# A change to a kernel

A Trainium2 kernel in raw Bass. Each change is traced through the code before it is run; then its result is given, and at the end why.

## The inputs

From the reference program:

~~~python
D_MODEL = 2048
BATCH = 1
SEQ = 256
DEPTH = 2
DEC_BATCH = 8
DEC_SEQ = 8
PAST_LEN = 2048
PAGE_SIZE = 128
N_MIXERS = 2
N_POOL_LAYERS = (DEPTH + 1) // 2
N_MLSTM_LAYERS = DEPTH // 2
POOL_WINDOWS = (2, 4, 8, 16)
N_POOL_GROUPS = len(POOL_WINDOWS)
POOL_GROUP_DIM = D_MODEL // N_POOL_GROUPS
POOL_BUF = max(POOL_WINDOWS) - 1
MLSTM_HEADS = 4
QK_DIM = D_MODEL // 2
V_DIM = D_MODEL
QK_HEAD_DIM = QK_DIM // MLSTM_HEADS
V_HEAD_DIM = V_DIM // MLSTM_HEADS
MLSTM_IN_DIM = 2 * QK_DIM + 2 * V_DIM + 2 * MLSTM_HEADS
CHUNK = 64
GATE_CAP = 15.0
D_FF = 4 * D_MODEL
EPS = 1e-6
kernel_name = "hybrid_pool_mlstm_decoder_step"
_drawn_inputs = setup_inputs
def setup_inputs(seed: int = 0) -> dict:
    key = jax.random.key(seed)
    ks = jax.random.split(key, 20)
    nrm = jax.random.normal
    f32 = jnp.float32
    b_i = 0.1 * nrm(ks[10], (N_MLSTM_LAYERS, MLSTM_HEADS), f32)
    b_f = jnp.linspace(3.0, 6.0, MLSTM_HEADS, dtype=f32)[None, :] + 0.1 * nrm(ks[11], (N_MLSTM_LAYERS, MLSTM_HEADS), f32)
    return {
        "x_prompt": nrm(ks[0], (BATCH, SEQ, D_MODEL), f32),
        "x_sample": nrm(ks[1], (DEC_BATCH, DEC_SEQ, D_MODEL), f32),
        "state_pool": nrm(ks[2], (N_POOL_LAYERS, DEC_BATCH, POOL_BUF, D_MODEL), f32),
        "state_mlstm_C": 0.05 * nrm(ks[3], (N_MLSTM_LAYERS, DEC_BATCH, MLSTM_HEADS, QK_HEAD_DIM, V_HEAD_DIM), f32),
        "state_mlstm_n": 0.1 * nrm(ks[4], (N_MLSTM_LAYERS, DEC_BATCH, MLSTM_HEADS, QK_HEAD_DIM), f32),
        "state_mlstm_m": nrm(ks[5], (N_MLSTM_LAYERS, DEC_BATCH, MLSTM_HEADS), f32),
        "norm_mix": 1.0 + 0.02 * nrm(ks[6], (DEPTH, D_MODEL), f32),
        "norm_ffn": 1.0 + 0.02 * nrm(ks[7], (DEPTH, D_MODEL), f32),
        "norm_final": 1.0 + 0.02 * nrm(ks[8], (D_MODEL,), f32),
        "pool_w": nrm(ks[9], (N_POOL_LAYERS, N_POOL_GROUPS, POOL_GROUP_DIM, POOL_GROUP_DIM), f32) * POOL_GROUP_DIM ** -0.5,
        "pool_scale": 1.0 + 0.02 * nrm(ks[12], (N_POOL_LAYERS, D_MODEL), f32),
        "mlstm_w_in": nrm(ks[13], (N_MLSTM_LAYERS, D_MODEL, MLSTM_IN_DIM), f32) * D_MODEL ** -0.5,
        "mlstm_b_gate": jnp.concatenate([b_i, b_f], axis=-1),
        "mlstm_head_norm": 1.0 + 0.02 * nrm(ks[14], (N_MLSTM_LAYERS, V_DIM), f32),
        "mlstm_w_out": nrm(ks[15], (N_MLSTM_LAYERS, V_DIM, D_MODEL), f32) * V_DIM ** -0.5,
        "ffn_w_up": nrm(ks[16], (DEPTH, D_MODEL, D_FF), f32) * D_MODEL ** -0.5,
        "ffn_w_down": nrm(ks[17], (DEPTH, D_FF, D_MODEL), f32) * D_FF ** -0.5,
    }
def setup_inputs(seed=0):
    import zlib
    import numpy as np
    out = dict(_drawn_inputs(seed))
    spreads = {}
    factors = {}
    for name, (base, spread) in spreads.items():
        noise = np.random.default_rng([zlib.crc32(name.encode()), seed]).standard_normal(out[name].shape)
        drawn = base * np.exp(spread * noise) if base else spread * noise
        out[name] = __import__('jax').numpy.asarray(drawn.astype(out[name].dtype))
    for name, factor in factors.items():
        out[name] = (out[name] * factor).astype(out[name].dtype)
    return out
~~~

## The kernel

This version passes the check below. Parts that the changes do not touch are left out, as marked.

~~~python
from contextlib import ExitStack
import numpy as np
import concourse.bass as bass
from concourse import mybir
F32 = mybir.dt.float32
F32R = mybir.dt.float32r
ACT = mybir.ActivationFunctionType
ALU = mybir.AluOpType
P = 128
D = 2048
KT = D // P
TP, NSEQ, TS = 256, 8, 8
NS = NSEQ * TS
T = TP + NS
TT = 3
ROWS = (P, P, NS)
EPS = 1e-6
RING = 4
CK = 2
NC = 512
MT = NC // P
CH = KT // CK
LEAD = 3
GROUPS = 4
PAD = 15
B0, B1, BS, BP = 0, P + 16, 2 * P + 16, 2 * P + 16 + NS
B_ALL = BP + NS
HEADS, DK, DV = 4, 256, 512
QSCALE = DK ** -0.5
CAP = 15.0
NEG = -1e30
GP = 32
D_FF = 4 * D
SLICES = D_FF // D
V_MIX, V_FFN, V_FIN, V_SCALE, V_HEAD, V_ALL = 0, 32, 64, 80, 96, 112
S_FFN0, S_QKV, S_O, S_OUT, S_FFN1, S_END = 0, 32, 40, 44, 48, 80
R_NEGM, R_E, R_WI, R_DEC, R_WK, R_ALL = 0, T, 2 * T, 2 * T + NS, 2 * T + NS + 16, 3 * T + NS + 16
BC = T + NS + 16
def chunk_no(s, c):
    return s * CH + (2 * GROUPS + c)
def used(s, c):
    return s * (CH + MT - 1) + (5 * GROUPS + (c + 1 if c < CH - 1 else CH + MT - 1))
def tile_done(s, m):
    return s * (CH + MT - 1) + (5 * GROUPS + CH + m)
def pool_used(g, c):
    return 5 * g + (1 if c == 0 else 5)
def pool_tile(g, m):
    return 5 * g + 2 + m
def used_before(s, c):
    if c >= RING:
        return used(s, c - RING)
    if isinstance(s, int) and s == 0:
        return pool_used((RING + c) // 2, c % 2)
    return used(s - 1, c + CH - RING)
def tiles_out(s, m):
    return s * MT + (MT * GROUPS + m + 1)
def fill_list():
    prep = lambda h: [("turn", h, t) for t in range(TT)] + [("rows", h, 0), ("score", h, 0)]
    out = [("cols", 0, 0)] + prep(0)
    for h in range(HEADS):
        out += [("num", h, 0), ("updp", h, 0)]
        pieces = prep(h + 1) if h + 1 < HEADS else []
        for b in range(NSEQ):
            if 1 <= b <= len(pieces):
                out.append(pieces[b - 1])
            out.append(("upd", h, b))
    return out
FILL = {f: n + 1 for n, f in enumerate(fill_list())}
ACT_FILL = {f: n + 1 for n, f in enumerate([f for f in fill_list() if f[0] in ("turn", "rows", "updp")])}
X3_USES = {u: n + 1 for n, u in enumerate(["den0", "n0", "den1", "n1", "ms0", "den2", "n2", "ms1", "den3", "n3", "ms2", "ms3"])}
def item(b):
    return 0 if b == "prompt" else b + 1
def c_slot(b):
    return item(b) % 3
def c_loads(h, b):
    return (3 if c_slot(b) else 2) * h + b // 3 + 1
def c_stores(h, b):
    return 3 * h + item(b) // 3 + 1
WARM = (6, 4, 9)
ACT_HALVES = ((0, 0), (0, 1), (2, 0))
DVE_HALVES = ((1, 0), (1, 1), (2, 1))
def bc(ap, shape):
    return ap.unsqueeze(1).broadcast_to(shape)
def build(nc, A, O):
    with ExitStack() as ctx:
        def sb(name, shape, dt=F32, where=ctx):
            return where.enter_context(nc.sbuf_tensor(name, shape, dt))
        def head_rows(name, shape, where=ctx):
            full = sb(name, [GP + HEADS] + shape, F32, where)
            return full[GP:GP + HEADS, :] if len(shape) == 1 else full[GP:GP + HEADS, :, :]
        def sem(name):
            return ctx.enter_context(nc.semaphore(name))
        hT = sb("hT", [P, KT, T])
        w_raw = sb("w_raw", [P, RING, CK, NC])
        w_hi = sb("w_hi", [P, RING, CK, NC], F32R)
        w_lo = sb("w_lo", [P, RING, CK, NC], F32R)
        ident = sb("ident", [P, P])
        ones = sb("ones", [P, P])
        causal = sb("causal", [P, P])
        causal_s = sb("causal_s", [P, NS])
        seqmask = sb("seqmask", [P, TT, 1 + NSEQ])
        fold = sb("fold", [P, NS])
        vecs = sb("vecs", [P, V_ALL])
        Rb = sb("Rb", [P, T])
        rv = sb("rv", [P, T])
        acc = sb("acc", [P, T])
        sqt = sb("sqt", [P, T])
        xcol = sb("xcol", [P, 4])
        rcol = sb("rcol", [P, 4])
        bgate = head_rows("bgate", [2])
# ... lines 111 to 128 left out
            vrow = sb("vrow", [P, P], F32, r)
# ... lines 130 to 146 left out
        with ExitStack() as r:
# ... lines 148 to 155 left out
            ST = sb("ST", [P, 512], F32, r)
            EW = sb("EW", [P, T + NS], F32, r)
# ... lines 158 to 172 left out
        G = ctx.enter_context(nc.psum_tensor("G", [P, MT, 512], F32))
        X = [ctx.enter_context(nc.psum_tensor(f"X{i}", [P, 512], F32)) for i in range(4)]
        x_in = [sem(f"x_in{t}") for t in range(TT)]
        state_in = [sem(f"state_in{i}") for i in range(2)]
        gain_in = [sem(f"gain_in{i}") for i in range(2)]
        vecs_in = sem("vecs_in")
# ... lines 179 to 185 left out
        consts = sem("consts")
        w_hi_ok = sem("w_hi_ok")
        w_lo_ok = sem("w_lo_ok")
        gemm = sem("gemm")
        evicted = sem("evicted")
# ... lines 191 to 204 left out
        vec_turned = sem("vec_turned")
        vecs_ok = sem("vecs_ok")
# ... lines 207 to 269 left out
        def vec(n):
            return vecs[:, n:n + 1]
        def tok(t):
            return slice(t * P, t * P + ROWS[t])
        def state_no(h, b):
            return NSEQ * h + b
        def head_block(h):
            return 4 * h
        def z_block(h):
            return 0 if h < 3 else 12
        def sq_block(h):
            return 4 if h < 3 else 8
        def att(h):
            return qkv[:, KT + 4 * h:KT + 4 * h + 4, :]
        def seqs(row, a=0):
            return row[:, a + TP:a + T].rearrange("h (b t) -> h b t", t=TS)
        def scan(eng, link, op):
            for n in range(8):
                w, a, b = 1 << n, scan_p[n % 2], scan_p[1 - n % 2]
                link(eng.tensor_tensor(b[:, P:], a[:, P:], a[:, P - w:P + TP - w], op))
            for n in range(3):
                w, a, b = 1 << n, scan_s[n % 2], scan_s[1 - n % 2]
                link(eng.tensor_tensor(b[:, :, 4:], a[:, :, 4:], a[:, :, 4 - w:4 + TS - w], op))
        block = ctx.enter_context(nc.Block())
        @block.sync
        def _(sp):
            state = A["state_pool"][0].rearrange("b r d -> (b r) d")
            parts = (slice(0, NC), slice(NC, D))
            for t in range(TT):
                src = A["x_prompt"][0, t * P:(t + 1) * P, :] if t < 2 else A["x_sample"].rearrange("b t d -> (b t) d")
                if t == 2:
                    sp.dma_start(gain[:, parts[0]], A["norm_mix"][0:1, parts[0]].broadcast_to([P, NC])).then_inc(gain_in[0], 16)
                sp.dma_start(xrow[0:ROWS[t], t, :], src).then_inc(x_in[t], 16)
            sp.dma_start(srow[0:NSEQ * PAD, parts[0]], state[:, parts[0]]).then_inc(state_in[0], 16)
            sp.dma_start(gain[:, parts[1]], A["norm_mix"][0:1, parts[1]].broadcast_to([P, D - NC])).then_inc(gain_in[1], 16)
            sp.dma_start(srow[0:NSEQ * PAD, parts[1]], state[:, parts[1]]).then_inc(state_in[1], 16)
            for name, at in (("norm_mix", V_MIX), ("norm_ffn", V_FFN), ("norm_final", V_FIN),
                             ("pool_scale", V_SCALE), ("mlstm_head_norm", V_HEAD)):
                src = A[name]
                src = src.rearrange("(k p) -> k p", p=P) if len(src.shape) == 1 else src.rearrange("l (k p) -> (l k) p", p=P)
                sp.dma_start(vrow[at:at + src.shape[0], :], src).then_inc(vecs_in, 16)
            def load(s, c, src):
                sp.wait_ge(w_lo_ok, chunk_no(s, c) - RING + 1)
                sp.dma_start(w_raw[:, c % RING], src).then_inc(w_in[c % RING], 16)
            def state_load(h, b):
                if b > 1:
                    sp.wait_ge(c_out[c_slot(b)], 16 * (c_stores(h, b) - 1))
                elif h:
                    sp.wait_ge(c_out[c_slot(b)], 16 * c_stores(h - 1, b + 6))
                sp.dma_start(cst[:, c_slot(b)], c_dram[b, h]).then_inc(c_in[c_slot(b)], 16)
            def state_store(h, b):
                if b == "prompt":
                    sp.wait_ge(drained, FILL["updp", h, 0])
                    sp.wait_ge(drained_a, ACT_FILL["updp", h, 0])
                    sp.dma_start(c_new_p[h], cst[:, 0]).then_inc(c_out[0], 16)
                else:
                    sp.wait_ge(drained, FILL["upd", h, b])
                    sp.dma_start(c_new[b, h], cst[:, c_slot(b)]).then_inc(c_out[c_slot(b)], 16)
            for g in range(GROUPS):
# ... lines 329 to 333 left out
                if g == 2:
                    sp.wait_ge(u_ok, TT * GROUPS)
                    sp.dma_start(O["pool_prompt"][0, 0], u[P - PAD:P, 1, :]).then_inc(pool_out, 16)
                    for b in range(NSEQ):
                        sp.dma_start(O["pool_sample"][0, b, PAD - TS:, :], u[b * TS:(b + 1) * TS, 2, :]).then_inc(pool_out, 16)
                    sp.dma_start(O["pool_sample"][0, :, 0:PAD - TS, :], A["state_pool"][0, :, TS:PAD, :]).then_inc(pool_out, 16)
            def ffn(layer, s0):
                with sp.Fori(0, SLICES) as sl:
                    with sp.Fori(0, MT) as j:
                        for c in range(CH):
                            load(s0 + sl * 8 + j, c, w_up[layer][c][:, :, bass.ds(sl * D + j * NC, NC)])
                    with sp.Fori(0, MT) as j:
                        for c in range(CH):
                            load(s0 + 4 + sl * 8 + j, c, w_down[layer][sl, c][:, :, bass.ds(j * NC, NC)])
# ... lines 348 to 388 left out
        def _(pool):
            n_chain = [0]
            def link(ins):
                n_chain[0] += 1
                ins.then_inc(pool_c, 1)
                pool.wait_ge(pool_c, n_chain[0])
            def select(ap, pattern, cm, base=0, op=ALU.is_ge, fill=0.0):
                link(pool.affine_select(out=ap, in_=ap, compare_op=op, fill=fill, base=base, pattern=pattern,
                                        channel_multiplier=cm))
            link(pool.memset(rcol[:, :], 1.0))
            link(pool.memset(ident[:, :], 0.0))
            pool.affine_select(out=ident[:, :], in_=ident[:, :], compare_op=ALU.not_equal, fill=1.0, base=0,
                               pattern=[[-1, P]], channel_multiplier=1).then_inc(consts, 1)
            pool.wait_ge(consts, 1)
            for g in range(GROUPS):
                w = 2 << g
# ... lines 405 to 435 left out
            def squares(j, base, tiles=KT):
                if j:
                    pool.wait_ge(r_inv, 2 * j)
                link(pool.memset(acc[:, :], 0.0))
                for k in range(tiles):
                    pool.wait_ge(evicted, base + k + 1)
                    pool.tensor_tensor(sqt[:, :], hT[:, k, :], hT[:, k, :], ALU.mult).then_inc(sq_ok, 1)
                    pool.wait_ge(sq_ok, KT * j + k + 1)
                    pool.tensor_tensor(acc[:, :], acc[:, :], sqt[:, :], ALU.add).then_inc(ssq_ok, 1)
                    pool.wait_ge(ssq_ok, KT * j + k + 1)
            squares(0, 0)
            def ffn(layer, s0):
                f0 = 16 * SLICES * layer
                with pool.Fori(0, SLICES) as sl:
                    with pool.Fori(0, MT) as j:
                        hidden_tiles(f0 + sl * KT + j * MT, s0 + sl * 8 + j, j * MT)
            def hidden_tiles(first, s, k0):
                for m in range(MT):
                    hi = a_hi[:, bass.ds(k0 + m, 1), :]
                    lo = a_lo[:, bass.ds(k0 + m, 1), :]
                    pool.wait_ge(evicted, tiles_out(s, m))
                    pool.tensor_tensor(sq[:, m % 2], relu[:, m], relu[:, m], ALU.mult).then_inc(a_sq_ok, 1)
                    pool.wait_ge(a_sq_ok, first + m + 1)
                    pool.wait_ge(a_hi_ok, first + m + 1)
                    pool.tensor_tensor(lo, sq[:, m % 2:m % 2 + 1], hi.bitcast(F32), ALU.subtract).then_inc(a_lo_ok, 1)
# ... lines 461 to 511 left out
            def weigh_keys(h):
                pool.wait_ge(drained, FILL["turn", h, 2])
                kp, ks = kvp[:, :, DV:], kvs[:, h % 2, DV:]
                pool.tensor_tensor(kp, kp, cols[:, 1:4:2, h].unsqueeze(2).broadcast_to([P, 2, DK]),
                                   ALU.mult).then_inc(kw_ok, 1)
                pool.tensor_scalar(ks, ks, cols[:, 5, h:h + 1], None, ALU.mult).then_inc(kw_ok, 1)
            def head_squares(h):
                pool.wait_ge(att_s, h + 1)
                s4 = qkv[:, sq_block(h):sq_block(h) + 4, :]
                link(pool.tensor_tensor(s4, att(h), att(h), ALU.mult))
                link(pool.tensor_tensor(s4[:, 0:2], s4[:, 0:2], s4[:, 2:4], ALU.add))
                if h:
                    pool.wait_ge(x3_filled, X3_USES[f"ms{h - 1}"])
                pool.tensor_tensor(hss[:, :], s4[:, 0], s4[:, 1], ALU.add).then_inc(hss_ok, 1)
            def query(h, b):
                pool.wait_ge(q2_ok, 2 * (h + 1))
                n, old = state_no(h, b), slice((b - 1) % NSEQ * TS, ((b - 1) % NSEQ + 1) * TS)
                if n:
                    pool.wait_ge(qc_done, n)
                at = slice(b * TS, (b + 1) * TS)
                pool.memset(qz[:, :, :, old].bitcast(F32), 0.0).then_inc(qz_ok, 1)
                pool.tensor_copy(qz[:, :, :, at], q2[:, :, :, at]).then_inc(qz_ok, 1)
# ... lines 534 to 552 left out
            ffn(1, S_FFN1)
            squares(3, MT * GROUPS + MT * (S_END - MT), KT - MT)
        @block.scalar
        def _(act):
            def split(s, c):
                act.wait_ge(w_in[c % RING], (s * (CH // RING) + 2 + c // RING + 1) * 16)
                act.wait_ge(gemm, used_before(s, c))
                act.activation(w_hi[:, c % RING], w_raw[:, c % RING], ACT.Copy).then_inc(w_hi_ok, 1)
            def split_pool(n):
                act.wait_ge(w_in[n % RING], 16 * (n // RING + 1))
                if n >= RING:
                    act.wait_ge(gemm, pool_used((n - RING) // 2, n % 2))
                act.activation(w_hi[:, n % RING], w_raw[:, n % RING], ACT.Copy).then_inc(w_hi_ok, 1)
            def slab(s, after=None, mid=None, last=False):
                for i in range(CH):
                    c = LEAD + i
                    if c < CH:
                        split(s, c)
                    elif not last:
                        split(s + 1, c - CH)
                    if mid and i in mid:
                        mid[i]()
                for m in range(MT):
                    if after:
                        after(m)
            def root(j, dst, src):
                act.wait_ge(r_inv, 2 * j)
                act.activation(dst, src, ACT.Sqrt).then_inc(r_ok, 1)
            for t in range(TT):
                act.wait_ge(x_in[t], 16)
                act.wait_ge(consts, 1)
                if t:
                    act.wait_ge(x_sq, t)
                act.activation(junk[0:ROWS[t], :], xrow[0:ROWS[t], t, :], ACT.Square,
                               accum_out=xcol[0:ROWS[t], t:t + 1]).then_inc(x_sq, 1)
                for q in range(2):
                    if q == 1:
                        act.wait_ge(r0_inv, 2 * t + 2)
                        r = rcol[0:ROWS[t], t:t + 1]
                        act.activation(r, r, ACT.Sqrt).then_inc(r0_ok, 1)
                    act.wait_ge(x_turned, GROUPS * t + q + 1)
                    act.activation(hT[:, MT * q:MT * q + MT, tok(t)],
                                   G[:, q, 0:MT * ROWS[t]].rearrange("p (a r) -> p a r", r=ROWS[t]),
                                   ACT.Copy).then_inc(x_kept_a, 1)
            split_pool(0)
            split_pool(1)
            def op_split(j, k, scale):
                act.activation(op_hi[:, k, :], hT[:, k, :], ACT.Copy, scale=scale).then_inc(op_hi_ok, 1)
            def d_hi(g):
                for i in range(MT):
                    act.wait_ge(d_ok, MT * g + i + 1)
                    act.activation(a_hi[:, MT * g + i, :], X[i][:, 0:T], ACT.Copy).then_inc(d_hi_ok, 1)
            d_hi(0)
            split_pool(2)
            d_hi(1)
            act.wait_ge(u_ok, TT * GROUPS)
            for g in range(GROUPS):
                for n in (2 * g + LEAD, 2 * g + LEAD + 1):
                    split_pool(n) if n < 8 else split(0, n - 8)
                if g + 2 < GROUPS:
                    d_hi(g + 2)
                for k in range(MT * g, MT * g + MT):
                    act.wait_ge(evicted, k + 1)
                    op_split(0, k, vec(V_FFN + k))
            def hidden(s, first, k0):
                def after(m):
                    act.wait_ge(evicted, tiles_out(s, m))
                    act.activation(a_hi[:, bass.ds(k0 + m, 1), :], relu[:, m:m + 1], ACT.Square).then_inc(a_hi_ok, 1)
                return after
            def norm_op(s, j, col):
                def after(m):
                    act.wait_ge(evicted, tiles_out(s, m))
                    op_split(j, (s % 4) * MT + m, vec(col + (s % 4) * MT + m))
                return after
# ... lines 627 to 679 left out
            def root2(h):
                act.wait_ge(r2_inv, h + 1)
                act.activation(r2b[:, :], r2b[:, :], ACT.Sqrt).then_inc(r2_ok, 1)
            def key_hi(h, b):
                if b > 1:
                    act.wait_ge(filled, FILL["upd", h, b - 2])
                act.activation(kwb[:, b % 2, :], kvs[:, h % 2, DV:], ACT.Copy,
                               scale=seqmask[:, 2, 1 + b:2 + b]).then_inc(kwb_hi_ok, 1)
            def state_hi(h, b):
                n = state_no(h, b)
                act.wait_ge(c_in[c_slot(b)], 16 * c_loads(h, b))
                if n:
                    act.wait_ge(qc_done, n)
                act.activation(c_hi[:, :, :], cst[:, c_slot(b)], ACT.Copy).then_inc(c_hi_ok, 1)
            def att_hi(k):
                act.wait_ge(att_ok, k // 4 + 1)
                act.activation(a_hi[:, k, :], qkv[:, KT + k, :], ACT.Copy).then_inc(att_hi_ok, 1)
            for h in range(HEADS):
# ... lines 698 to 726 left out
                act.activation(hs[:, :], X[2][:, :], ACT.Copy).then_inc(hs_kept, 1)
                act.wait_ge(evicted, tiles_out(S_O + h, MT - 1))
                z4 = qkv[:, z_block(h):z_block(h) + 4, :]
                act.activation(z4, z4, ACT.Sigmoid).then_inc(ez_ok, 1)
            def third_head_hi():
                act.wait_ge(hss_ok, HEADS)
                for k in range(8, 12):
                    att_hi(k)
            def last_head_hi():
                for k in range(12, KT):
                    att_hi(k)
# ... lines 738 to 743 left out
            def keep(j):
                act.wait_ge(y_turned, j + 1)
                act.activation(yrow[:, 0, j * NC:(j + 1) * NC], X[0][:, :], ACT.Copy).then_inc(y_kept_a, 1)
                act.activation(yrow[0:NS, 2, j * NC:(j + 1) * NC], X[2][0:NS, :], ACT.Copy).then_inc(y_kept_a, 1)
            def end_square(m):
                act.wait_ge(evicted, tiles_out(S_END - 1, m))
                act.activation(relu[:, m, :], hT[:, KT - MT + m, :], ACT.Square).then_inc(sq_end, 1)
            act.wait_ge(a_lo_ok, 2 * SLICES * KT)
# ... lines 752 to 759 left out
            for t, half in ACT_HALVES:
                y = yrow[0:ROWS[t], t, half * D // 2:(half + 1) * D // 2]
                act.activation(y, y, ACT.Copy, scale=rcol[0:ROWS[t], t:t + 1]).then_inc(y_done_a, 1)
        @block.vector
        def _(v):
            n_chain = [0]
            def link(ins):
                n_chain[0] += 1
                ins.then_inc(dve, 1)
                v.wait_ge(dve, n_chain[0])
            def lo_of(slot):
                v.tensor_tensor(w_lo[:, slot], w_raw[:, slot], w_hi[:, slot].bitcast(F32), ALU.subtract).then_inc(w_lo_ok, 1)
            def split(s, c):
                v.wait_ge(w_hi_ok, chunk_no(s, c) + 1)
                lo_of(c % RING)
            def split_pool(n):
                v.wait_ge(w_hi_ok, n + 1)
                lo_of(n % RING)
            def slab(s, evict, mid=None, last=False):
                for i in range(CH):
                    c = LEAD + i
                    if c < CH:
                        split(s, c)
                    elif not last:
                        split(s + 1, c - CH)
                    if mid and i in mid:
                        mid[i]()
                for m in range(MT):
                    v.wait_ge(gemm, tile_done(s, m))
                    evict(m)
            def inverse(j, dst, src, n):
                v.tensor_scalar(dst, src, 1.0 / n, EPS, ALU.mult, ALU.add).then_inc(r_inv, 1)
                v.wait_ge(r_inv, 2 * j - 1)
                v.reciprocal(dst, dst).then_inc(r_inv, 1)
            def tile_inverse(t):
                for q in range(2, GROUPS):
                    v.wait_ge(x_turned, GROUPS * t + q + 1)
                    v.tensor_copy(hT[:, MT * q:MT * q + MT, tok(t)],
                                  G[:, q, 0:MT * ROWS[t]].rearrange("p (a r) -> p a r", r=ROWS[t])).then_inc(x_kept_d, 1)
                v.wait_ge(x_sq, t + 1)
                r = rcol[0:ROWS[t], t:t + 1]
                v.tensor_scalar(r, xcol[0:ROWS[t], t:t + 1], 1.0 / D, EPS, ALU.mult, ALU.add).then_inc(r0_inv, 1)
                v.wait_ge(r0_inv, 2 * t + 1)
                v.reciprocal(r, r).then_inc(r0_inv, 1)
            def less_token(g):
                v.wait_ge(band_drawn, g + 1)
                for at, n in ((B0, P), (B1, P), (BS, NS)):
                    ins = v.tensor_tensor(band[:, g, at:at + n], band[:, g, at:at + n], ident[:, 0:n], ALU.subtract)
                ins.then_inc(band_ok, 1)
            def normalised(g):
                cols_g = slice(g * NC, (g + 1) * NC)
                v.wait_ge(gain_in[1 if g else 0], 16)
                for t in range(TT):
                    rows = slice(0, ROWS[t])
                    if g == 0:
                        tile_inverse(t)
                        v.wait_ge(r0_ok, t + 1)
                    v.scalar_tensor_tensor(out=u[rows, t, cols_g], in0=xrow[rows, t, cols_g], scalar=rcol[rows, t:t + 1],
                                           in1=gain[rows, cols_g], op0=ALU.mult, op1=ALU.mult).then_inc(u_ok, 1)
                if g:
                    less_token(g)
            def d_lo(g):
                for i in range(MT):
                    k = MT * g + i
                    v.wait_ge(d_hi_ok, k + 1)
                    v.tensor_tensor(a_lo[:, k, :], X[i][:, 0:T], a_hi[:, k, :].bitcast(F32), ALU.subtract).then_inc(d_lo_ok, 1)
            def op_split(j, k, col):
                v.wait_ge(op_hi_ok, KT * j + k + 1)
                v.scalar_tensor_tensor(out=op_lo[:, k, :], in0=hT[:, k, :], scalar=vec(col + k),
                                       in1=op_hi[:, k, :].bitcast(F32), op0=ALU.mult, op1=ALU.subtract).then_inc(op_lo_ok, 1)
            v.wait_ge(consts, 1)
            less_token(0)
            normalised(0)
            v.wait_ge(vec_turned, 1)
            v.tensor_copy(vecs[:, :], X[3][:, T:T + V_ALL]).then_inc(vecs_ok, 1)
            normalised(1)
            split_pool(0)
            d_lo(0)
            normalised(2)
            split_pool(1)
            split_pool(2)
            d_lo(1)
            normalised(3)
            for g in range(GROUPS):
                for n in (2 * g + LEAD, 2 * g + LEAD + 1):
                    split_pool(n) if n < 8 else split(0, n - 8)
                for m in range(MT):
                    k = MT * g + m
                    v.wait_ge(gemm, pool_tile(g, m))
                    v.scalar_tensor_tensor(out=hT[:, k, :], in0=G[:, m, 0:T], scalar=vec(V_SCALE + k), in1=hT[:, k, :],
                                           op0=ALU.mult, op1=ALU.add).then_inc(evicted, 1)
                if g + 2 < GROUPS:
                    d_lo(g + 2)
                for k in range(MT * g, MT * g + MT):
                    op_split(0, k, V_FFN)
            v.wait_ge(pool_out, 16 * (2 + NSEQ))
            def hidden(s, first):
                def evict(m):
                    if not (isinstance(first, int) and first == 0):
                        v.wait_ge(a_lo_ok, first + m - 3)
                        v.wait_ge(a_hi_ok, first + m - 3)
                    v.scalar_tensor_tensor(out=relu[:, m], in0=G[:, m, 0:T], scalar=0.0, in1=Rb[:, :], op0=ALU.max,
                                           op1=ALU.mult).then_inc(evicted, 1)
                return evict
            def add(k0):
                def evict(m):
                    h = hT[:, bass.ds(k0 + m, 1), :]
                    v.tensor_tensor(h, G[:, m:m + 1, 0:T], h, ALU.add).then_inc(evicted, 1)
                return evict
            def add_norm(s, j, col):
                k0 = (s % 4) * MT
                def evict(m):
                    h = hT[:, k0 + m, :]
                    v.tensor_tensor(h, G[:, m, 0:T], h, ALU.add).then_inc(evicted, 1)
                    if m:
                        op_split(j, k0 + m - 1, col)
                    if m == MT - 1:
                        op_split(j, k0 + m, col)
                return evict
            def ffn(layer, s0, rj):
                f0 = KT * SLICES * layer
                def norm():
                    v.wait_ge(r_sum, rj)
                    inverse(rj, rv[:, :], X[3][:, 0:T], D)
                def ready():
                    v.wait_ge(r_ok, rj)
# ... lines 886 to 902 left out
            def proj(pos):
                def evict(m):
                    v.tensor_tensor(qkv[:, bass.ds(pos(m), 1), :], G[:, m:m + 1, 0:T], bc(Rb[:, :], [P, 1, T]),
                                    ALU.mult).then_inc(evicted, 1)
                return evict
            q_pos = lambda j: lambda m: j * 8 + (4 * (m // 2) + m % 2)
            k_pos = lambda j: lambda m: j * 8 + (4 * (m // 2) + 2 + m % 2)
            def norm():
                v.wait_ge(r_sum, 2)
                inverse(2, rv[:, :], X[3][:, 0:T], D)
            def gate_rows():
                v.wait_ge(small_in, 32)
                v.tensor_scalar(bgate[:, :], bgate[:, :], 1.0 / CAP, None, ALU.mult).then_inc(gz_ok, 1)
                v.wait_ge(gates_sum, 1)
                v.wait_ge(r_ok, 2)
                v.tensor_tensor(gz[:, 0, :], X[0][GP:GP + HEADS, 0:T], Rb[GP:GP + HEADS, :], ALU.mult).then_inc(gz_ok, 1)
                v.tensor_tensor(gz[:, 1, :], X[0][64:64 + HEADS, 0:T], Rb[64:64 + HEADS, :], ALU.mult).then_inc(gz_ok, 1)
# ... lines 920 to 924 left out
            scan(v, link, ALU.max)
            v.tensor_scalar(mrow[:, 0:TP], scan_p[0][:, P:], 0.0, None, ALU.max).then_inc(m_ok, 1)
            v.tensor_tensor(seqs(mrow), scan_s[1][:, :, 4:], m0[:, :].unsqueeze(2).broadcast_to([HEADS, NSEQ, TS]),
                            ALU.max).then_inc(m_ok, 1)
            with v.Fori(0, 3) as j:
                slab(S_QKV + 4 + j, proj(lambda m: j * MT + (KT + m)))
            def token_gates():
                v.wait_ge(filled, FILL["cols", 0, 0])
                v.tensor_copy(cols[:, :, :], X[0][:, 0:24].rearrange("p (a h) -> p a h", h=HEADS))
                v.tensor_copy(dect[:, :], X[1][0:1 + NSEQ, 0:HEADS]).then_inc(drained, 1)
                v.wait_ge(drained, FILL["cols", 0, 0])
# ... lines 936 to 974 left out
            def mean_square(h):
                v.wait_ge(x3_filled, X3_USES[f"ms{h}"])
                v.tensor_scalar(r2b[:, :], X[3][:, 0:T], 1.0 / DV, EPS, ALU.mult, ALU.add).then_inc(x3_read, 1)
                v.wait_ge(x3_read, X3_USES[f"ms{h}"])
                v.reciprocal(r2b[:, :], r2b[:, :]).then_inc(r2_inv, 1)
            def gated(h):
                z4 = qkv[:, z_block(h):z_block(h) + 4, :]
                v.wait_ge(ez_ok, h + 1)
                v.wait_ge(r2_ok, h + 1)
                for i in range(4):
                    ins = v.scalar_tensor_tensor(out=att(h)[:, i], in0=att(h)[:, i], scalar=vec(V_HEAD + 4 * h + i),
                                                 in1=r2b[:, :], op0=ALU.mult, op1=ALU.mult)
                link(ins)
                v.tensor_tensor(att(h), att(h), z4, ALU.mult).then_inc(att_ok, 1)
            def a_lo_of(k):
                v.wait_ge(att_hi_ok, k + 1)
                v.tensor_tensor(a_lo[:, k, :], qkv[:, KT + k, :], a_hi[:, k, :].bitcast(F32), ALU.subtract).then_inc(att_lo_ok, 1)
            def samples_out(h):
                v.wait_ge(x2_turned, h + 1)
                v.tensor_tensor(att(h)[:, :, TP:T], X[2][:, 0:4 * NS].rearrange("p (a t) -> p a t", t=NS),
                                bc(rds[:, :], [P, 4, NS]), ALU.mult).then_inc(att_s, 1)
            def state_lo(h, b):
                v.wait_ge(c_hi_ok, state_no(h, b) + 1)
                v.tensor_tensor(c_lo[:, :, :], cst[:, c_slot(b)], c_hi[:, :, :].bitcast(F32), ALU.subtract).then_inc(c_lo_ok, 1)
            def key_lo(h, b):
                v.wait_ge(kwb_hi_ok, NSEQ * h + b + 1)
                half = slice(NS, 2 * NS)
                v.scalar_tensor_tensor(out=kwb[half, b % 2, :], in0=kvs[half, h % 2, DV:],
                                       scalar=seqmask[half, 2, 1 + b:2 + b], in1=kwb[half, b % 2, :].bitcast(F32),
                                       op0=ALU.mult, op1=ALU.subtract).then_inc(kwb_ok, 1)
            for h in range(HEADS):
# ... lines 1006 to 1034 left out
                for c in range(CH):
# ... lines 1036 to 1054 left out
                    if c == CH - 1:
                        for m in range(MT):
                            v.wait_ge(gemm, tile_done(S_O + h, m))
                            v.tensor_tensor(qkv[:, z_block(h) + m, :], G[:, m, 0:T], Rb[:, :], ALU.mult).then_inc(evicted, 1)
                    v.wait_ge(filled, FILL["upd", h, c])
                    for t in range(2):
# ... lines 1061 to 1065 left out
            def third_head_lo():
                for k in range(8, 12):
                    a_lo_of(k)
                mean_square(HEADS - 1)
            def last_head_lo():
                for k in range(12, KT):
                    a_lo_of(k)
# ... lines 1073 to 1080 left out
            def keep(j):
                v.wait_ge(y_turned, j + 1)
                v.tensor_copy(yrow[:, 1, j * NC:(j + 1) * NC], X[1][:, :]).then_inc(y_kept_d, 1)
            for j in range(MT):
                def evict(m, j=j):
                    k = j * MT + m
                    h = hT[:, k, :]
                    v.tensor_tensor(h, G[:, m, 0:T], h, ALU.add).then_inc(evicted, 1)
                    v.wait_ge(evicted, tiles_out(S_END - MT + j, m))
                    v.tensor_scalar(yT[:, k, :], h, vec(V_FIN + k), None, ALU.mult).then_inc(y_ok, 1)
                slab(S_END - MT + j, evict, {2: lambda: keep(j - 1)} if j else None, last=j == MT - 1)
            v.wait_ge(r_sum, 4)
            v.tensor_scalar(rcol[:, 0:2], X[3][:, 0:2], 1.0 / D, EPS, ALU.mult, ALU.add)
            v.tensor_scalar(rcol[0:NS, 2:3], X[3][0:NS, 2:3], 1.0 / D, EPS, ALU.mult, ALU.add).then_inc(r_inv, 1)
            v.wait_ge(r_inv, 7)
            v.reciprocal(rcol[:, 0:TT], rcol[:, 0:TT]).then_inc(r_inv, 1)
            keep(MT - 1)
            v.wait_ge(r_ok, 4)
            v.wait_ge(y_kept_a, 2 * MT)
            v.wait_ge(y_kept_d, MT)
            for t, half in DVE_HALVES:
                y = yrow[0:ROWS[t], t, half * D // 2:(half + 1) * D // 2]
                v.tensor_scalar(y, y, rcol[0:ROWS[t], t:t + 1], None, ALU.mult).then_inc(y_done_d, 1)
        @block.tensor
        def _(pe):
            def turn(out, in_, rows=P):
                if in_.shape[-1] == P:
                    return pe.transpose(out, in_, ident[0:rows, 0:rows])
                return pe.matmul(out, in_, ident[0:rows, 0:rows], start=True, stop=True, skip_group_check=True)
            def chunk(slot, hi, lo, k0, first, last, tile=None, ready=None):
                for m in range(MT):
                    if tile:
                        tile(m)
                    for t in range(CK):
                        k = k0 + t
                        if ready and m == 0:
                            ready(k)
                        w = slice(m * P, (m + 1) * P)
                        pe.matmul(G[:, m, 0:T], w_hi[:, slot, t, w], hi[:, k, :], start=first and t == 0, stop=False)
                        pe.matmul(G[:, m, 0:T], w_hi[:, slot, t, w], lo[:, k, :], start=False, stop=False)
                        ins = pe.matmul(G[:, m, 0:T], w_lo[:, slot, t, w], hi[:, k, :], start=False,
                                        stop=last and t == CK - 1)
                    if last:
                        ins.then_inc(gemm, 1)
                if not last:
                    ins.then_inc(gemm, 1)
            def slab(s, hi, lo, ready=None, mid=None):
                for c in range(CH):
                    pe.wait_ge(w_lo_ok, chunk_no(s, c) + 1)
                    free = (lambda m: pe.wait_ge(evicted, s * MT + (MT * (GROUPS - 1) + m + 1))) if c == 0 else None
                    chunk(c % RING, hi, lo, CK * c, c == 0, c == CH - 1, free, ready)
                    if mid:
                        mid(c)
            def keep_warm(n):
                for _ in range(n):
                    pe.matmul(X[0][:, 0:P], ident[:, :], ident[:, :], start=True, stop=True)
            pe.wait_ge(consts, 1)
            keep_warm(9)
            for t in range(TT):
                pe.wait_ge(x_in[t], 16)
                for q in range(GROUPS):
                    if t:
                        kept = x_kept_a if q < 2 else x_kept_d
                        pe.wait_ge(kept, 2 * (t - 1) + q % 2 + 1)
                    for i in range(MT):
                        k = MT * q + i
                        ins = pe.transpose(G[:, q, i * ROWS[t]:(i + 1) * ROWS[t]], xrow[0:ROWS[t], t, k * P:(k + 1) * P],
                                           ident[0:ROWS[t], 0:ROWS[t]])
                    ins.then_inc(x_turned, 1)
                keep_warm(WARM[t])
            pe.wait_ge(vecs_in, 16 * 5)
            pe.transpose(X[3][:, T:T + V_ALL], vrow[0:V_ALL, :], ident[0:V_ALL, 0:V_ALL]).then_inc(vec_turned, 1)
            def differences(g):
                pe.wait_ge(u_ok, TT * (g + 1))
                pe.wait_ge(band_ok, g + 1)
                pe.wait_ge(state_in[1 if g else 0], 16)
                for i in range(MT):
                    f = slice((MT * g + i) * P, (MT * g + i + 1) * P)
                    if g:
                        pe.wait_ge(d_lo_ok, MT * (g - 1) + i + 1)
                    pe.matmul(X[i][:, 0:P + 16], u[:, 0, f], band[:, g, B0:B1], start=True, stop=False, skip_group_check=True)
                    pe.matmul(X[i][:, P:TP], u[:, 1, f], band[:, g, B1:BS], start=False, stop=False, skip_group_check=True)
                    pe.matmul(X[i][:, TP:T], u[0:NS, 2, f], band[0:NS, g, BS:BP], start=False, stop=False, skip_group_check=True)
                    pe.matmul(X[i][:, TP:T], srow[0:NSEQ * PAD, f], band[0:NSEQ * PAD, g, BP:B_ALL], start=False, stop=True,
                              skip_group_check=True).then_inc(d_ok, 1)
            pe.wait_ge(vecs_ok, 1)
            differences(0)
            for g in range(GROUPS):
                if g + 1 < GROUPS:
                    differences(g + 1)
                pe.wait_ge(d_lo_ok, MT * (g + 1))
                for c in range(2):
                    n = 2 * g + c
                    pe.wait_ge(w_lo_ok, n + 1)
                    if n == 0:
                        pe.wait_ge(x_kept_a, 2 * TT)
                        pe.wait_ge(x_kept_d, 2 * TT)
                    free = (lambda m: pe.wait_ge(evicted, MT * (g - 1) + m + 1)) if g and c == 0 else None
                    chunk(n % RING, a_hi, a_lo, 4 * g + CK * c, c == 0, c == 1, free)
            def norm_sum(j):
                pe.wait_ge(ssq_ok, KT * j + KT)
                pe.matmul(X[3][:, 0:T], ones[:, :], acc[:, :], start=True, stop=True).then_inc(r_sum, 1)
            def op_ready(j):
                return lambda k: pe.wait_ge(op_lo_ok, KT * j + k + 1)
            def down_ready(first):
                return lambda k: pe.wait_ge(a_lo_ok, first + (k + 1))
            def ffn(layer, s0, j_op):
                f0 = KT * SLICES * layer
                slab(s0, op_hi, op_lo, op_ready(j_op), lambda c: norm_sum(j_op) if c == 4 else None)
                with pe.Fori(1, MT) as j:
                    slab(s0 + j, op_hi, op_lo)
                with pe.Fori(0, MT) as j:
                    slab(s0 + 4 + j, a_hi, a_lo, down_ready(f0))
                with pe.Fori(1, SLICES - 1) as sl:
                    with pe.Fori(0, MT) as j:
                        slab(s0 + sl * 8 + j, op_hi, op_lo)
                    with pe.Fori(0, MT) as j:
                        slab(s0 + 4 + sl * 8 + j, a_hi, a_lo, down_ready(f0 + sl * KT))
                sl = SLICES - 1
# ... lines 1200 to 1215 left out
            def bank_free(f):
                n = order.index(f)
                if n:
                    pe.wait_ge(drained, n)
                    for e in reversed(order[:n]):
                        if e in ACT_FILL:
                            pe.wait_ge(drained_a, ACT_FILL[e])
                            break
            def token_gates():
                pe.wait_ge(gates_exp, 1)
                pe.wait_ge(gz_ok, 3)
                eye = ident[GP:GP + HEADS, GP:GP + HEADS]
                for t in range(TT):
                    for n, row in enumerate((grow[:, tok(t)], gates[:, R_WK + t * P:R_WK + t * P + ROWS[t]])):
                        at = 4 * (2 * t + n)
                        for r in range(0, P, ROWS[t]):
                            pe.matmul(X[0][r:r + ROWS[t], at:at + HEADS], row, eye, start=at == 0, stop=True,
                                      skip_group_check=True)
                pe.matmul(X[1][0:1 + NSEQ, 0:HEADS], gates[:, R_DEC:R_DEC + 1 + NSEQ], eye,
                          start=True, stop=True).then_inc(filled, 1)
            def prep(h, i):
                q = head_block(h)
                if i < TT:
                    bank_free(("turn", h, i))
                    pe.wait_ge(evicted, tiles_out(S_QKV + (7 if h else 4), MT - 1))
                    for r in range(0, P, ROWS[i]):
                        for n in range(4):
# ... lines 1243 to 1264 left out
            def head_norm_sum(h):
                use = X3_USES[f"ms{h}"]
                pe.wait_ge(hss_ok, h + 1)
                pe.wait_ge(x3_read, use - 1)
                pe.matmul(X[3][:, 0:T], ones[:, :], hss[:, :], start=True, stop=True).then_inc(x3_filled, 1)
            def samples_turned(h):
                pe.wait_ge(hs_kept, h + 1)
                for n in range(4):
                    ins = pe.matmul(X[2][:, n * NS:(n + 1) * NS], hs[:, n * P:(n + 1) * P], fold[:, :], start=True, stop=True,
                                    skip_group_check=True)
                ins.then_inc(x2_turned, 1)
            for h in range(HEADS):
# ... lines 1277 to 1303 left out
                for c in range(CH):
                    s = S_O + h
                    pe.wait_ge(w_lo_ok, chunk_no(s, c) + 1)
                    free = (lambda m: pe.wait_ge(evicted, tiles_out(s - 1, m))) if c == 0 else None
                    chunk(c % RING, op_hi, op_lo, CK * c, c == 0, c == CH - 1, free)
                    if c == 0:
# ... lines 1310 to 1336 left out
            samples_turned(HEADS - 1)
            slab(S_OUT, a_hi, a_lo, lambda k: pe.wait_ge(att_lo_ok, k + 1),
                 lambda c: head_norm_sum(HEADS - 1) if c == 2 else None)
            with pe.Fori(1, MT) as j:
                slab(S_OUT + j, a_hi, a_lo)
            ffn(1, S_FFN1, 2)
            def y_back(j):
                pe.wait_ge(y_ok, (j + 1) * MT)
                if j:
                    pe.wait_ge(y_kept_a, 2 * j)
                    pe.wait_ge(y_kept_d, j)
                for t in range(TT):
                    for m in range(MT):
                        ins = turn(X[t][0:ROWS[t], m * P:(m + 1) * P], yT[:, j * MT + m, tok(t)])
                ins.then_inc(y_turned, 1)
            def token_sums(x, first, last):
                for t in range(TT):
                    ins = pe.matmul(X[3][0:ROWS[t], t:t + 1], x[:, tok(t)], ones[:, 0:1], start=first and t == 0, stop=last,
                                    skip_group_check=True)
                return ins
# ... lines 1357 to 1366 left out
_INS = ["x_prompt", "x_sample", "state_pool", "state_mlstm_C", "state_mlstm_n", "state_mlstm_m", "norm_mix",
        "norm_ffn", "norm_final", "pool_w", "pool_scale", "mlstm_w_in", "mlstm_b_gate", "mlstm_head_norm",
        "mlstm_w_out", "ffn_w_up", "ffn_w_down"]
_OUTS = [("y_prompt", (1, TP, D)), ("y_sample", (NSEQ, TS, D)), ("pool_prompt", (1, 1, PAD, D)),
# ... lines 1371 to 1373 left out
def kernel(**inputs):
# ... lines 1375 to 1378 left out
    for name in _INS:
        a = np.ascontiguousarray(inputs[name])
        arrays[f"in_{name}"] = a
        ins[name] = nc.dram_tensor(f"in_{name}", a.shape, F32, kind="ExternalInput").ap()
    for name, shape in _OUTS:
        outs[name] = nc.dram_tensor(f"out_{name}", shape, F32, kind="ExternalOutput").ap()
# ... lines 1385 to 1388 left out
~~~

## The check

Each version is built for the chip and then run in the instruction-level simulator with its race detector on. The run must end, and the outputs must be finite and agree with the reference within bounds. A version can fail by a data race, a semaphore race, a deadlock, NaN or inf, wrong values, a read of memory that it has not written, or a refusal by the build. The simulator fills memory that was never written with NaN and refuses most reads of bytes that still belong to an earlier tile.

## Change 1, to the kernel above

~~~diff
--- before.py
+++ after.py
@@ -76,7 +76,7 @@
     return (3 if c_slot(b) else 2) * h + b // 3 + 1
 def c_stores(h, b):
     return 3 * h + item(b) // 3 + 1
-WARM = (6, 4, 9)
+WARM = (0, 4, 2, 0, 4, 6, 6)
 ACT_HALVES = ((0, 0), (0, 1), (2, 0))
 DVE_HALVES = ((1, 0), (1, 1), (2, 1))
 def bc(ap, shape):
@@ -578,9 +578,10 @@
             def root(j, dst, src):
                 act.wait_ge(r_inv, 2 * j)
                 act.activation(dst, src, ACT.Sqrt).then_inc(r_ok, 1)
+            act.wait_ge(consts, 1)
+            act.activation(xcol[:, 3:4], rcol[:, 3:4], ACT.Sqrt)
             for t in range(TT):
                 act.wait_ge(x_in[t], 16)
-                act.wait_ge(consts, 1)
                 if t:
                     act.wait_ge(x_sq, t)
                 act.activation(junk[0:ROWS[t], :], xrow[0:ROWS[t], t, :], ACT.Square,
@@ -808,12 +809,13 @@
                 ins.then_inc(band_ok, 1)
             def normalised(g):
                 cols_g = slice(g * NC, (g + 1) * NC)
-                v.wait_ge(gain_in[1 if g else 0], 16)
                 for t in range(TT):
                     rows = slice(0, ROWS[t])
                     if g == 0:
                         tile_inverse(t)
                         v.wait_ge(r0_ok, t + 1)
+                    if t == 0:
+                        v.wait_ge(gain_in[1 if g else 0], 16)
                     v.scalar_tensor_tensor(out=u[rows, t, cols_g], in0=xrow[rows, t, cols_g], scalar=rcol[rows, t:t + 1],
                                            in1=gain[rows, cols_g], op0=ALU.mult, op1=ALU.mult).then_inc(u_ok, 1)
                 if g:
@@ -830,8 +832,6 @@
             v.wait_ge(consts, 1)
             less_token(0)
             normalised(0)
-            v.wait_ge(vec_turned, 1)
-            v.tensor_copy(vecs[:, :], X[3][:, T:T + V_ALL]).then_inc(vecs_ok, 1)
             normalised(1)
             split_pool(0)
             d_lo(0)
@@ -843,6 +843,10 @@
             for g in range(GROUPS):
                 for n in (2 * g + LEAD, 2 * g + LEAD + 1):
                     split_pool(n) if n < 8 else split(0, n - 8)
+                if g == 0:
+                    v.wait_ge(vec_turned, 1)
+                    v.tensor_copy(vecs[:, :], G[:, MT - 1, T:T + V_ALL]).then_inc(vecs_ok, 1)
+                    v.wait_ge(vecs_ok, 1)
                 for m in range(MT):
                     k = MT * g + m
                     v.wait_ge(gemm, pool_tile(g, m))
@@ -1139,6 +1143,8 @@
             for t in range(TT):
                 pe.wait_ge(x_in[t], 16)
                 for q in range(GROUPS):
+                    if t == 1:
+                        keep_warm(WARM[q])
                     if t:
                         kept = x_kept_a if q < 2 else x_kept_d
                         pe.wait_ge(kept, 2 * (t - 1) + q % 2 + 1)
@@ -1147,9 +1153,7 @@
                         ins = pe.transpose(G[:, q, i * ROWS[t]:(i + 1) * ROWS[t]], xrow[0:ROWS[t], t, k * P:(k + 1) * P],
                                            ident[0:ROWS[t], 0:ROWS[t]])
                     ins.then_inc(x_turned, 1)
-                keep_warm(WARM[t])
-            pe.wait_ge(vecs_in, 16 * 5)
-            pe.transpose(X[3][:, T:T + V_ALL], vrow[0:V_ALL, :], ident[0:V_ALL, 0:V_ALL]).then_inc(vec_turned, 1)
+                keep_warm(WARM[GROUPS + t])
             def differences(g):
                 pe.wait_ge(u_ok, TT * (g + 1))
                 pe.wait_ge(band_ok, g + 1)
@@ -1163,7 +1167,6 @@
                     pe.matmul(X[i][:, TP:T], u[0:NS, 2, f], band[0:NS, g, BS:BP], start=False, stop=False, skip_group_check=True)
                     pe.matmul(X[i][:, TP:T], srow[0:NSEQ * PAD, f], band[0:NSEQ * PAD, g, BP:B_ALL], start=False, stop=True,
                               skip_group_check=True).then_inc(d_ok, 1)
-            pe.wait_ge(vecs_ok, 1)
             differences(0)
             for g in range(GROUPS):
                 if g + 1 < GROUPS:
@@ -1175,6 +1178,9 @@
                     if n == 0:
                         pe.wait_ge(x_kept_a, 2 * TT)
                         pe.wait_ge(x_kept_d, 2 * TT)
+                        pe.wait_ge(vecs_in, 16 * 5)
+                        pe.transpose(G[:, MT - 1, T:T + V_ALL], vrow[0:V_ALL, :],
+                                     ident[0:V_ALL, 0:V_ALL]).then_inc(vec_turned, 1)
                     free = (lambda m: pe.wait_ge(evicted, MT * (g - 1) + m + 1)) if g and c == 0 else None
                     chunk(n % RING, a_hi, a_lo, 4 * g + CK * c, c == 0, c == 1, free)
             def norm_sum(j):
~~~

### Trace

1. The hunks in order.
   - `WARM` goes from three entries to seven.
   - ACT waits `consts` once before its token loop and runs an added `ACT.Sqrt` from `rcol[:, 3:4]` into `xcol[:, 3:4]`.
   - `normalised` takes its `gain_in` wait after `tile_inverse(0)`.
   - VectorE loses the copy of `vecs` out of `X[3][:, T:T + V_ALL]` after `normalised(0)`.
   - VectorE gains a copy out of `G[:, MT - 1, T:T + V_ALL]`, inside the pool loop at `g == 0`, after its two splits.
   - PE gets `keep_warm(WARM[q])` at `t == 1` and `keep_warm(WARM[GROUPS + t])` after each t. It loses the early `vecs_in` wait and the transpose into `X[3]`.
   - PE loses `pe.wait_ge(vecs_ok, 1)` before `differences(0)`.
   - PE gains the `vecs_in` wait and the transpose into G bank 3 at `n == 0`.

2. `WARM`: at `t == 1`, q = 0..3 reads 0, 4, 2, 0. The trailing call reads indices 4, 5, 6, giving 4, 6, 6. Seven entries cover these. The warm matmuls write `X[0][:, 0:P]`, and no engine reads `X[0]` before `differences(0)`. The first matmul there has `start=True` and comes later on the same queue, where the Trainium skill (PSUM) says matmul writes land in issue order. Harmless.

3. Added Sqrt: who writes `rcol[:, 3]`? `link(pool.memset(rcol[:, :], 1.0))` completes before the ident work that increments `consts`, and ACT waits `consts` first. The output column 3 is disjoint from the accumulator columns `t:t + 1`, t = 0..2. The visible readers of `xcol` take columns 0 to 2. One `consts` wait suffices for the loop, because the semaphore does not go down in the printed lines. SBUF operands are legal for ACT.

4. `gain_in`: at `t == 0` the wait still precedes the first `scalar_tensor_tensor` that reads `gain`, for g = 0 and for g >= 1, and t = 1, 2 follow on the same engine. `tile_inverse` does not read `gain`. Closed.

5. Shape and prior contents of the new PSUM place: T = 256 + 64 = 320 and V_ALL = 112, so columns 320..431 of a 512-column bank. The x transposes used bank 3 in columns 0..511 for t = 0, 1 (4 × 128) and 0..255 for t = 2. Before the new transpose PE waits `x_kept_a >= 6` and `x_kept_d >= 6`; two increments per t make 6, so VectorE has finished reading bank 3. `vecs_in >= 80` covers the five DMAs into `vrow`. The input is fp32 [112, 128], the output [128, 112]. No fault there.

6. Does `chunk(0, ...)` destroy the transposed vectors? Its m = 3 matmul with `start=True` writes `G[:, 3, 0:T]`, columns 0..319, and clears written-bits over the whole bank. The PSUM page of the Trainium skill says only bits are cleared and bytes outside the output keep their data, readable by VectorE. The values survive.

7. Are all readers of `vecs` after the copy? VectorE waits `vecs_ok >= 1` before the first eviction, whose scalar is `vec(V_SCALE + k)`. ACT `op_split(0, k, vec(V_FFN + k))` waits `evicted >= k + 1`, which follows that eviction. The removed early copy leaves no printed reader between.

8. Could the new order deadlock? VectorE at g = 0 runs `split_pool(3)` and `split_pool(4)`. The latter waits `w_hi_ok >= 5`. ACT's fifth increment is `split_pool(4)`, which waits `gemm >= pool_used(0, 0) = 1`. PE raises `gemm` to 1 at the end of chunk n = 0, which needs `w_lo_ok >= 1` and `d_lo_ok >= 4`, both from VectorE work issued before the loop. `vec_turned` is incremented before chunk 0. No cycle.

9. Now the access to bank 3 itself. Which PE writes to that bank can meet the VectorE read?
   - Chunk n = 0 writes bank 3 at m = 3, and its last matmul increments `gemm` to 1. By step 8, VectorE's copy follows `w_hi_ok >= 5`, hence `gemm >= 1`. Chunk 0 is ordered before the copy.
   - Chunk n = 1 waits only `pe.wait_ge(w_lo_ok, 2)`. That value is reached by `split_pool(1)`, long before the pool loop on VectorE. Here `c = 1`, so `free` is None; `ready` is None too. PE therefore goes straight from chunk 0 into chunk 1.
   - In chunk 1, m = 3 issues six matmuls (2 t × 3 products) into `G[:, 3, 0:T]`.

10. Is there an edge from the copy to those six matmuls? `vecs_ok` is incremented by the copy. The PE wait on it was the line removed before `differences(0)`, and the new place has none. VectorE's `evicted` increments also follow the copy, but PE first tests them for chunk n = 2 (`g and c == 0`, `evicted >= 1`), after chunk 1. No edge in that direction.

11. Is there an edge from chunk 1 to the copy instead? VectorE waits `gemm >= pool_tile(0, m)`, 2 to 5, only after the copy. Before it, the strongest value implied is `gemm >= 1`. So the copy and chunk 1's m = 3 matmuls are unordered both ways.

12. Are the two accesses in conflict although the columns differ (0..319 against 320..431)? The PSUM page of the Trainium skill says a TensorE write and a VectorE read on one bank and quadrant at once raise a collision, even at disjoint columns, and the reader mostly gets wrong data. Both accesses span all 128 partitions of bank 3, hence all four quadrants.

13. Is overlap in time plausible? After `gemm = 1`, ACT converts 1024 elements per partition for slot 0, then VectorE subtracts as many, and the copy follows. At 0.83 and 1.04 ns per element that is about 2 µs plus fixed costs. PE meanwhile runs 18 matmuls of 320 columns (about 136 ns each warm at one column per cycle, 2.4 µs) before reaching m = 3, whose six last about 0.8 µs. The windows lie side by side, and no semaphore keeps them apart.

14. Remaining place: the lifetime of `vrow`. The transpose now reads it later, and the memory of its scope may be reused. That allocation is in the lines left out, and no verdict is taken from it. The hidden-tile writers that do print follow `evicted` counts, which themselves follow `vec_turned`.

15. Weighing: the warm-up, Sqrt, gain and count changes hold, and data in bank 3 survives the clear. What stands is the VectorE copy from G bank 3 beside chunk 1's PE writes to the same bank, left unordered when the `vecs_ok` wait on PE went. The forecast is a PSUM bank conflict reported as a race. The remaining doubt is whether the detector judges by bank or by bytes, since the columns are disjoint.

Verdict before the run: it fails with a data race (chance of passing: 23 in 100).

### Result

The version failed with a data race.

~~~text
PsumBankConflict: PSUM bank conflict (core 0): DVE READ(G) and the earlier PE WRITE(G) both use PSUM bank 3, partitions 0-31, and nothing orders them: the earlier instruction is PE instruction #160 and engine DVE is only synchronized with PE instructions through #136.
Prior Instruction I-6612 :  PE Matmult out=[dt.float32@G_set+1536:[[2048, 128], [1, 320]]] in=[dt.float32r@a_hi_set+960:[[5120, 128], [1, 320]], dt.float32r@w_lo_set+1920:[[4096, 128], [1, 128]]] start_tensor_calc=False stop_tensor_calc=True tile_size=(128, 128) tile_position=(0, 0)  update:S[gemm]++1
Current Instruction I-4036 : DVE TensorCopy wait:S[vec_turned]>=1 out=[dt.float32@vecs_set:[[112, 128], [1, 112]]] in=[dt.float32@G_set+1856:[[2048, 128], [1, 112]]]  update:S[vecs_ok]++1
~~~

## Trying a fix

Steps 9 to 12 found this fault. DVE's copy reads `G_set+1856`, bank 3; PE #160, at `G_set+1536`, is chunk 1's last m = 3 matmul. DVE's #136 is chunk 0's last. The copy needs `gemm >= pool_tile(0, MT - 1)`, 5, which adds no PE wait.

~~~diff
--- before.py
+++ after.py
@@ -846,4 +846,5 @@
                 if g == 0:
                     v.wait_ge(vec_turned, 1)
+                    v.wait_ge(gemm, pool_tile(0, MT - 1))
                     v.tensor_copy(vecs[:, :], G[:, MT - 1, T:T + V_ALL]).then_inc(vecs_ok, 1)
                     v.wait_ge(vecs_ok, 1)
~~~

The copy now follows #160, and PE's next writes to bank 3, in chunk n = 2, wait `evicted >= 4`, which follows the copy. Chunk 1 needs only `w_lo_ok >= 2` and earlier work, so 5 is reached without the copy and no cycle appears. No count changes. The remaining risks are a check on reading bytes whose written-bits were cleared, and the left-out lifetime of `vrow`; both seem small. Chance of passing: 88 in 100.

The patched version passed the check.

The run confirms that the added wait ended the reported conflict and brought no deadlock or wrong value; the patched version was not run on a chip. The patch cures the fault. It gives up an overlap: at g = 0 the evictions of m = 0 to 2 can no longer start during chunk 1. "The copy needs" is too strong: a PE wait on `vecs_ok` before chunk n = 1 would order the two the other way.

## Why change 1 failed

The rule that decides the case is that a TensorE write and a VectorE read of one PSUM bank and quadrant must be ordered, even at disjoint columns.

Before the change the vectors went through `X[3]`, and `pe.wait_ge(vecs_ok, 1)` stood before `differences(0)`.

A chip would be harmed where the two accesses overlap; whether they do was not run.

The trace in hindsight. The forecast was right. Steps 9 to 11 decided it, and step 12 supplied the bank rule.

The message settles the doubt left in step 15: disjoint columns were reported, so the detector judges by bank. It names partitions 0-31, one of the four quadrants counted in step 12.

Step 14 left open the memory of `vrow`, which rests on left-out lines. The patched version keeps the late transpose of `vrow`, so no fault showed there in the simulator. Step 13's timing is an estimate that no run measured.

To carry over. When a small PSUM result is parked in spare columns of a bank that matmuls also write, check that its reader is ordered against every chunk writing the same quadrants of that bank, including a later chunk that carries no wait of its own. When a wait is removed along with the old place, check which edge replaces it.
